# A change to a kernel

A Trainium2 kernel in raw Bass. Each change is traced through the code before it is run; then its result is given, and at the end why.

## The inputs

From the reference program:

~~~python
D_MODEL = 1024
BATCH = 1
SEQ = 256
DEPTH = 1
DEC_BATCH = 1
DEC_SEQ = 1024
PAST_LEN = 128
D_MIX = D_MODEL
POOL_WIDTH = D_MIX // 2
POOL_WINDOWS = (2, 4, 8, 16)
POOL_GROUP = POOL_WIDTH // len(POOL_WINDOWS)
MLSTM_WIDTH = D_MIX - POOL_WIDTH
MLSTM_HEADS = 4
MLSTM_HEAD_DIM = MLSTM_WIDTH // MLSTM_HEADS
CHUNK = 128
N_GATE_COLS = 4 * MLSTM_HEADS
OFF_POOL = 0
OFF_Q = OFF_POOL + POOL_WIDTH
OFF_K = OFF_Q + MLSTM_WIDTH
OFF_V = OFF_K + MLSTM_WIDTH
OFF_O = OFF_V + MLSTM_WIDTH
OFF_G = OFF_O + MLSTM_WIDTH
P_IN = OFF_G + N_GATE_COLS
N_GROUPS = 4
EXPERTS_PER_GROUP = 8
N_EXPERTS = N_GROUPS * EXPERTS_PER_GROUP
TOP_K_INNER = 2
D_EXPERT = D_MODEL // 2
MOE_BLOCK = 128
EPS = 1e-6
kernel_name = "hymba_pool_mlstm_hmoe_encoder"
_drawn_inputs = setup_inputs
def setup_inputs(seed: int = 0) -> dict:
    key = jax.random.key(seed)
    ks = jax.random.split(key, 20)
    f32 = jnp.float32
    nrm = lambda k, shape, s: jax.random.normal(k, shape, f32) * s
    H = MLSTM_HEADS
    i_bias = nrm(ks[6], (DEPTH, 2 * H), 0.1)
    f_bias = jnp.tile(jnp.linspace(3.0, 6.0, H, dtype=f32), 2)[None, :] + nrm(ks[7], (DEPTH, 2 * H), 0.1)
    return {
        "x_prompt": nrm(ks[0], (BATCH, SEQ, D_MODEL), 1.0),
        "x_sample": nrm(ks[1], (DEC_BATCH, DEC_SEQ, D_MODEL), 1.0),
        "norm1_g": 1.0 + nrm(ks[2], (DEPTH, D_MODEL), 0.05),
        "w_in": nrm(ks[3], (DEPTH, D_MODEL, P_IN), D_MODEL ** -0.5),
        "pool_w": nrm(ks[4], (DEPTH, len(POOL_WINDOWS), POOL_GROUP, POOL_GROUP), POOL_GROUP ** -0.5),
        "pool_scale": 1.0 + nrm(ks[5], (DEPTH, POOL_WIDTH), 0.1),
        "gate_b": jnp.concatenate([i_bias, f_bias], axis=-1),
        "head_norm_g": 1.0 + nrm(ks[8], (DEPTH, MLSTM_WIDTH), 0.05),
        "w_out": nrm(ks[9], (DEPTH, D_MIX, D_MODEL), D_MIX ** -0.5),
        "norm2_g": 1.0 + nrm(ks[10], (DEPTH, D_MODEL), 0.05),
        "router_group_w": nrm(ks[11], (DEPTH, D_MODEL, N_GROUPS), D_MODEL ** -0.5),
        "router_group_b": nrm(ks[12], (DEPTH, N_GROUPS), 0.01),
        "router_expert_w": nrm(ks[13], (DEPTH, D_MODEL, N_GROUPS, EXPERTS_PER_GROUP), D_MODEL ** -0.5),
        "router_expert_b": nrm(ks[14], (DEPTH, N_GROUPS, EXPERTS_PER_GROUP), 0.01),
        "expert_w_gate": nrm(ks[15], (DEPTH, N_EXPERTS, D_MODEL, D_EXPERT), D_MODEL ** -0.5),
        "expert_w_up": nrm(ks[16], (DEPTH, N_EXPERTS, D_MODEL, D_EXPERT), D_MODEL ** -0.5),
        "expert_w_down": nrm(ks[17], (DEPTH, N_EXPERTS, D_EXPERT, D_MODEL), D_EXPERT ** -0.5),
        "final_norm_g": 1.0 + nrm(ks[18], (D_MODEL,), 0.05),
    }
def setup_inputs(seed=0):
    import zlib
    import numpy as np
    out = dict(_drawn_inputs(seed))
    spreads = {}
    factors = {'router_group_b': 3.399, 'router_expert_b': 3.554}
    for name, (base, spread) in spreads.items():
        noise = np.random.default_rng([zlib.crc32(name.encode()), seed]).standard_normal(out[name].shape)
        drawn = base * np.exp(spread * noise) if base else spread * noise
        out[name] = __import__('jax').numpy.asarray(drawn.astype(out[name].dtype))
    for name, factor in factors.items():
        out[name] = (out[name] * factor).astype(out[name].dtype)
    return out
~~~

## The kernel

This version passes the check below. Parts that the changes do not touch are left out, as marked.

~~~python
from contextlib import ExitStack
import numpy as np
import concourse.bass as bass
from concourse import mybir
F32 = mybir.dt.float32
F32R = mybir.dt.float32r
BF16 = mybir.dt.bfloat16
I32 = mybir.dt.int32
ALU = mybir.AluOpType
ACT = mybir.ActivationFunctionType
AX = mybir.AxisListType
P = 128
KB = 1024
EPS = 1e-6
MASKED = -1e30
def build(nc, x_prompt, x_sample, norm1_g, w_in, pool_w, pool_scale, gate_b, head_norm_g, w_out,
          norm2_g, router_group_w, router_group_b, router_expert_w, router_expert_b,
          expert_w_gate, expert_w_up, expert_w_down, final_norm_g, y_prompt, y_sample):
    S0, D = x_prompt.shape[1:]
    S1 = x_sample.shape[1]
    T = S0 + S1
    NT = T // P
    C0 = S0 // P
    KD = D // P
    NG = pool_w.shape[1]
    WINDOWS = (2, 4, 8, 16)
    H = head_norm_g.shape[1] // P
    PW, MW = NG * P, H * P
    GR = router_group_w.shape[2]
    EPG = router_expert_w.shape[3]
    E = GR * EPG
    F = expert_w_gate.shape[3]
    KF = F // P
# ... lines 34 to 39 stand in the diff
    list_dram = nc.dram_tensor("row_lists", (CAP * E, 1), I32).ap()
    pooled_dram = nc.dram_tensor("pooledT", (PW, T), F32).ap()
    ogate_dram = nc.dram_tensor("ogateT", (MW, T), F32).ap()
    rows_dram = nc.dram_tensor("gate_rows", (NT, H // 2, 4, 2, P), F32).ap()
# ... lines 44 to 46 left out
    base = (nc.sbuf_base + 63) // 64 * 64
    top = [base]
    def at(name, off, shape, dt):
        return nc.alloc_sbuf_tensor_at(name, shape, dt, offset=off)
    def const(name, shape, dt=F32):
        size = int(np.prod(shape[1:])) * (2 if dt == BF16 else 4)
        off = top[0]
        top[0] += (size + 31) // 32 * 32
        return at(name, off, shape, dt)
    ident = const("ident", [P, P])
# ... lines 57 to 62 stand in the diff
    hgain = const("hgain", [P, H])
    gbias = const("gbias", [64, 2])
# ... lines 65 to 78 left out
    ROWS = top[0]
    inter_rows = const("inter_rows", [P, T])
    negm_rows = const("negm_rows", [P, T])
# ... lines 82 to 87 stand in the diff
    rd21 = const("rd21", [P, NT])
    wts = const("wts", [P, 4, NT])
    chosen = const("chosen", [P, NT, E], BF16)
# ... lines 91 to 104 left out
    pos = [8, 16 + S0]
# ... lines 106 to 125 left out
    W_ST = W0 + 32 * KB
    ROWS2 = ROWS + 5 * KB
    WGT_F, QI_F, WGT_B, QI_B, KEY_B = range(5)
# ... lines 129 to 131 left out
        tile, first, _ = next(x for x in stages[st] if x[1] <= j < x[2])
# ... lines 133 to 143 left out
    def cbuf(name, shape, dt=F32):
        off = c_off[0]
        c_off[0] += (int(np.prod(shape[1:])) * 4 + 31) // 32 * 32
        return at(name, off, shape, dt)
    mix_hi = [at("mix_hi0", W_ST, [P, KD, P], F32R), cbuf("mix_hi1", [P, KD, P], F32R)]
# ... lines 149 to 154 stand in the diff
    sq_c = at("sq_c", X0 + 36 * KB, [P, D], F32)
    assert c_off[0] <= END - 4 * NT * D
# ... lines 157 to 162 left out
    gx = mbuf("gx", [P, 2, D])
# ... lines 164 to 169 left out
    ex_hi = mbuf("ex_hi", [P, 2, KD, P], F32R)
    ex_lo = mbuf("ex_lo", [P, 2, KD, P], F32R)
    ht_hi = mbuf("ht_hi", [P, 2, KF, P], F32R)
    ht_lo = mbuf("ht_lo", [P, 2, KF, P], F32R)
    rows_to = mbuf("rows_to", [P, NT * E + 1], I32)
# ... lines 175 to 180 left out
    psum = nc.alloc_psum_tensor("psum", [P, 8, 512], F32)
# ... lines 182 to 184 left out
    with ctx:
        ctx.enter_context(nc.allow_non_contiguous_dma(reason="one word to a partition"))
        def sem(name):
            return ctx.enter_context(nc.semaphore(name))
        consts_in, g1_in, list_set, rw_done = sem("consts_in"), sem("g1_in"), sem("list_set"), sem("rw_done")
# ... lines 190 to 195 stand in the diff
        sq_done, root_done, xn_done, xt_ready, xhi_done, xlo_done = (
            sem(n) for n in ("sq_done", "root_done", "xn_done", "xt_ready", "xhi_done", "xlo_done"))
# ... lines 198 to 214 left out
        hsum_done, hss_done, hroot_done, hrecip_done, hn_done, hT_ready, mixf_done, mixhi_done, mixlo_done = (
            sem(n) for n in ("hsum_done", "hss_done", "hroot_done", "hrecip_done", "hn_done", "hT_ready", "mixf_done",
                             "mixhi_done", "mixlo_done"))
        out_ready, x1_done, x1root_done, xn2_done, x1T_ready, x1T_done, logits_ready, logits_taken = (
            sem(n) for n in ("out_ready", "x1_done", "x1root_done", "xn2_done", "x1T_ready", "x1T_done", "logits_ready",
# ... lines 220 to 227 stand in the diff
        ehi_done, elo_done, piece_used, no_row, gx_zero, ext_ready, exhi_done, exlo_done = (
            sem(n) for n in ("ehi_done", "elo_done", "piece_used", "no_row", "gx_zero",
# ... lines 230 to 236 left out
        dve_step, act_step = sem("dve_step"), sem("act_step")
        block = ctx.enter_context(nc.Block())
        U, G, U_LAST, O, K, Q, VV = 0, NG - 1, NG, NG + 1, NG + 1 + H, NG + 1 + 2 * H, NG + 1 + 3 * H
        NSL = VV + H
        COL = {U: 0, U_LAST: (NG - 1) * P, Q: PW, K: PW + MW, VV: PW + 2 * MW, O: PW + 3 * MW}
        GATES = PW + 4 * MW
        N_EDGE = sum(w - 1 for w in WINDOWS)
# ... lines 244 to 250 stand in the diff
            for s in range(NS):
                proj += [(kind, first + c, s) for c in range(count)]
# ... lines 253 to 258 stand in the diff
            parts_after.setdefault(max(last_use[x] for x in range(m + 1)) - 1, []).append(m + 4)
# ... lines 260 to 274 left out
        for n, (kind, m, s) in enumerate(proj):
# ... lines 276 to 284 left out
        NU = 2 * NT
# ... lines 286 to 302 left out
        order = sorted(range(NT), key=complete_after)
# ... lines 304 to 310 left out
        N_EARLY = 2 * first_chunks
# ... lines 312 to 322 left out
        def wait(eng, s, value):
            if not isinstance(value, int) or value >= 1:
                eng.wait_ge(s, value)
        def slot_loads(i, b):
            return 8 * i + 16 - 8 * b
# ... lines 328 to 334 stand in the diff
                return c, c, c % NRG, 1
            return 12 * i - 4 + c, (8 + c) % NST, (2 + c) % NRG, i + c // 4
# ... lines 337 to 341 left out
        def _(sp):
# ... lines 343 to 355 left out
                             w_in[0, :, c:c + P].rearrange("(p k) n -> p k n", k=KD)).then_inc(w_load[m % 2], 16)
# ... lines 357 to 363 stand in the diff
                (hgain[:, :], head_norm_g[0].rearrange("(h c) -> c h", c=P)),
# ... lines 365 to 367 left out
                (rbias[:, 0:GR], router_group_b[0:1, :].broadcast_to([P, GR])),
# ... lines 369 to 381 stand in the diff
                        sp.wait_ge(ready, 1)
# ... lines 383 to 444 left out
                sp.dma_start(x1[:, t, :], tokens(t, x_prompt, x_sample)).then_inc(xc_in[i % 2], 16)
# ... lines 446 to 452 stand in the diff
                if i + 2 < N_EARLY and i >= 1:
# ... lines 454 to 494 left out
            def gu_in(i, c):
                w = expert_w_up if c % 2 else expert_w_gate
                kk = 2 * (c // 2)
                piece_in(gu_piece(i, c), w[0, bass.ds(i % E, 1), :, :]
                         .rearrange("a (p k) n -> p (a k) n", k=KD)[:, kk:kk + 2, :], True)
# ... lines 500 to 504 left out
            for c in range(4):
                gu_in(0, c)
            sp.wait_ge(out_ready, NT)
# ... lines 508 to 525 stand in the diff
# ... lines 526 to 542 left out
        def _(pool):
            def x_in_tile(t):
# ... lines 545 to 558 stand in the diff
                    pool.memset(w_st[:, G % 2, :, :], 0.0).then_inc(gate_slot_zero, 1)
            pool.memset(zero_row[:, :], 0.0).then_inc(consts_done, 1)
            pool.memset(onesb[:, :], 1.0).then_inc(consts_done, 1)
# ... lines 562 to 574 left out
            pool.iota(ramp_i[:, 0:EPG], pattern=[[-1, EPG]], base=EPG, channel_multiplier=0).then_inc(pool_step, 1)
            pool.iota(ramp_i[:, EPG:EPG + E], pattern=[[1, E]], base=0, channel_multiplier=0).then_inc(pool_step, 1)
# ... lines 577 to 582 stand in the diff
                dram = ogate_dram if kind == "o" else pooled_dram
# ... lines 584 to 586 left out
            for i in range(NB):
                pool.wait_ge(blk_in[stage_of(i)], stage_signals(stage_of(i), i + 1))
                for d, sign in enumerate((1, -1)):
                    logw = stage_part(stage_of(i), WGT_B if d else WGT_F)
                    ins = pool.affine_select(out=logw, in_=logw, compare_op=ALU.is_ge, fill=MASKED, base=0,
# ... lines 592 to 618 stand in the diff
                    pool.sem_inc(pool_past, 1)
                    rows = row_of[:, b:b + 1]
# ... lines 621 to 624 left out
            def rows_out(i, b):
# ... lines 626 to 630 left out
                pool.indirect_dma_start(
# ... lines 632 to 639 stand in the diff
            rows_in(2, 0)
# ... lines 641 to 653 left out
        def _(pe):
# ... lines 655 to 661 left out
            def x_transposes(t):
                pe.wait_ge(xn_done, t + 1)
                if t >= 2:
                    pe.wait_ge(xlo_done, t - 1)
                for k in range(KD):
                    last = pe.transpose(psum[:, 4 + 2 * (t % 2) + k // 4, (k % 4) * P:(k % 4 + 1) * P],
# ... lines 668 to 679 stand in the diff
# ... lines 680 to 689 left out
            def block_scores(i):
# ... lines 691 to 702 left out
                for hh_ in range(2):
                    last = pe.matmul(psum[:, 4 + i % 4, (2 + hh_) * P:(3 + hh_) * P], kT[:, 2 * pair + hh_, tok],
# ... lines 705 to 717 stand in the diff
# ... lines 718 to 765 left out
            def h_transposes(i):
                pe.wait_ge(hn_done, i + 1)
                if i >= 1:
                    pe.wait_ge(mixf_done, i)
                for k in range(H):
                    last = pe.transpose(psum[:, 4 if i else 2, k * P:(k + 1) * P],
                                        h_fb[:, 0, order[i], k * P:(k + 1) * P], ident[:, :])
                last.then_inc(hT_ready, 1)
# ... lines 774 to 792 left out
            def x1_transposes(t):
                pe.wait_ge(x1_done, t + 1)
                if t >= 1:
                    pe.wait_ge(x1T_done, t)
                for k in range(KD):
                    last = pe.transpose(psum[:, 5 + k // 4, (k % 4) * P:(k % 4 + 1) * P], x1[:, order[t], k:D:KD],
                                        ident[:, :])
                last.then_inc(x1T_ready, 1)
            def router(t):
# ... lines 802 to 808 stand in the diff
                    last = pe.matmul(psum[:, 7, 0:NL], x1T[:, k, :], rw[:, k, :], start=(k == 0), stop=(k == KD - 1))
                last.then_inc(logits_ready, 1)
            def ranks(t):
                pe.wait_ge(chosen_done, t + 1)
                for t2 in range(t):
                    pe.matmul(psum[:, 7, 64:64 + E], onesb[:, :], chosen[:, t2, :], start=(t2 == 0), stop=False)
                pe.matmul(psum[:, 7, 64:64 + E], laterb[:, :], chosen[:, t, :], start=(t == 0),
                          stop=True).then_inc(rank_ready, 1)
# ... lines 817 to 857 stand in the diff
# ... lines 858 to 879 left out
            def step(i, b):
                gate_up(i, b)
# ... lines 882 to 887 stand in the diff
# ... lines 888 to 897 left out
        def _(act):
            steps = [0]
            def link(ins):
                steps[0] += 1
                ins.then_inc(act_step, 1)
                act.wait_ge(act_step, steps[0])
            def w_part(m):
                act.wait_ge(w_load[m % 2], 16 * (m // 2 + 1 + (3 if m >= G and m % 2 == G % 2 else 0)))
                if m >= 4:
                    act.wait_ge(proj_ready, last_use[m - 4])
                act.activation(w_hi[:, m % 4, :, :], w_st[:, m % 2, :, :], ACT.Copy).then_inc(whi_done, 1)
            def x_part(t):
                act.wait_ge(xt_ready, t + 1)
                b = 4 + 2 * (t % 2)
                for half in range(2):
                    ins = act.activation(xT_hi[:, 4 * half:4 * half + 4, t * P:(t + 1) * P],
                                         psum[:, b + half, :].rearrange("p (k n) -> p k n", k=4), ACT.Copy)
                ins.then_inc(xhi_done, 1)
# ... lines 916 to 918 left out
            def gate_columns():
# ... lines 920 to 927 left out
                act.activation(decay[:, :, :], psum[:, 7, 256:256 + 2 * H * NT].rearrange("p (r c) -> p r c", r=2 * H),
# ... lines 929 to 943 stand in the diff
# ... lines 944 to 977 left out
# ... lines 978 to 984 stand in the diff
                    act.wait_ge(x_load[t % 3], 16 * (t // 3 + (t % 3 > 0)))
                act.activation(junk[:, :], x_in[:, t % 3, :], ACT.Square,
                               accum_out=stat[:, 0, t:t + 1]).then_inc(sq_done, 1)
# ... lines 988 to 1001 stand in the diff
# ... lines 1002 to 1010 left out
            def head_squares(i):
                t = order[i]
                act.wait_ge(hsum_done, i + 1)
                for h in range(H):
                    ins = act.activation(h_fb[:, 1, t, h * P:(h + 1) * P], h_fb[:, 0, t, h * P:(h + 1) * P],
                                         ACT.Square, accum_out=hstat[:, 0, i, h:h + 1])
                ins.then_inc(hss_done, 1)
# ... lines 1018 to 1035 left out
            for n in range(NU):
# ... lines 1037 to 1052 left out
                if i is not None:
# ... lines 1054 to 1061 stand in the diff
                act.wait_ge(x1_done, i + 1)
# ... lines 1063 to 1067 left out
            def x1T_part(i):
                act.wait_ge(x1T_ready, i + 1)
                if i >= 1:
                    act.wait_ge(logits_ready, i)
                for half in range(2):
                    ins = act.activation(x1T[:, 4 * half:4 * half + 4, :],
                                         psum[:, 5 + half, :].rearrange("p (k n) -> p k n", k=4), ACT.Copy)
                ins.then_inc(x1T_done, 1)
            def hi_part(piece):
                number, slot, r, loads = piece
# ... lines 1078 to 1097 stand in the diff
                    head_roots(t + 4, t + 5)
                if t + 3 < NT:
                    norm_heads(t + 3)
            act.wait_ge(chosen_done, NT)
# ... lines 1102 to 1112 stand in the diff
                               ACT.Copy).then_inc(hthi_done, 1)
# ... lines 1114 to 1121 left out
            def step(i, b, split=0):
# ... lines 1123 to 1130 left out
                for c in range(4):
                    hi_part(down_piece(i, c))
# ... lines 1133 to 1138 stand in the diff
            for c in range(4):
# ... lines 1140 to 1164 left out
        def _(dve):
            steps = [0]
            def link(ins):
                steps[0] += 1
                ins.then_inc(dve_step, 1)
                dve.wait_ge(dve_step, steps[0])
            def w_part(m):
                dve.wait_ge(whi_done, m + 1)
                dve.tensor_tensor(w_lo[:, m % 4, :, :], w_st[:, m % 2, :, :], w_hi[:, m % 4, :, :].bitcast(F32),
                                  ALU.subtract).then_inc(wlo_done, 1)
            def x_part(t):
                dve.wait_ge(xhi_done, t + 1)
                b = 4 + 2 * (t % 2)
                for half in range(2):
                    k = slice(4 * half, 4 * half + 4)
                    ins = dve.tensor_tensor(xT_lo[:, k, t * P:(t + 1) * P],
                                            psum[:, b + half, :].rearrange("p (k n) -> p k n", k=4),
                                            xT_hi[:, k, t * P:(t + 1) * P].bitcast(F32), ALU.subtract)
                ins.then_inc(xlo_done, 1)
            dve.memset(epsc[:, :], EPS)
            dve.memset(onec[:, :], 1.0).then_inc(small_done, 1)
            for first, width in ((0, 8), (pos[0] + S0, 8), (pos[1] + S1, 8)):
# ... lines 1187 to 1204 stand in the diff
                wait(dve, pooled, g)
# ... lines 1206 to 1241 left out
            def gates_in(s, n):
# ... lines 1243 to 1249 stand in the diff
            def gate_rows():
# ... lines 1251 to 1424 left out
            def route(t):
# ... lines 1426 to 1446 left out
                link(ins)
# ... lines 1448 to 1456 stand in the diff
                dve.tensor_copy(slot_i[:, t, :], slot_f).then_inc(slots_done, 1)
            def lo_part(piece):
                number, slot, r, _ = piece
                dve.wait_ge(ehi_done, number + 1)
                dve.tensor_tensor(e_lo[:, r, :, :], e_st[:, slot, :, :], e_hi[:, r, :, :].bitcast(F32),
                                  ALU.subtract).then_inc(elo_done, 1)
# ... lines 1463 to 1465 left out
            for t in range(NT + 1):
# ... lines 1467 to 1478 left out
# ... lines 1479 to 1490 stand in the diff
            link(dve.tensor_tensor(wts[:, 2, :], wts[:, 0, :], wts[:, 1, :], ALU.mult))
# ... lines 1492 to 1503 stand in the diff
                                  ht_hi[:, b, :, :].bitcast(F32), ALU.subtract).then_inc(htlo_done, 1)
# ... lines 1505 to 1512 left out
            def step(i, b, split=0):
# ... lines 1514 to 1521 left out
                for c in range(4):
                    lo_part(down_piece(i, c))
# ... lines 1524 to 1538 stand in the diff
# ... lines 1539 to 1591 left out
~~~

## The check

Each version is built for the chip and then run in the instruction-level simulator with its race detector on. The run must end, and the outputs must be finite and agree with the reference within bounds. A version can fail by a data race, a semaphore race, a deadlock, NaN or inf, wrong values, a read of memory that it has not written, or a refusal by the build. The simulator fills memory that was never written with NaN and refuses most reads of bytes that still belong to an earlier tile.

## Change 1, to the kernel above

~~~diff
--- before.py
+++ after.py
@@ -34,6 +34,7 @@
     NL = GR + E
     CAP = T
     SEGS = [(0, 512), (512, 512), (1024, 256)]
+    SPANS = SEGS + [(0, 256), (256, 256)]
     assert (NT, KD, NG, H, KF, E) == (10, 8, 4, 4, 4, 32) and D == 1024
     xn2_dram = nc.dram_tensor("xn2_scratch", (2 * T, D), F32).ap()
     y_dram = nc.dram_tensor("expert_rows", (2 * T + P, D), F32).ap()
@@ -57,6 +58,10 @@
     laterb = const("laterb", [P, P], BF16)
     onesb = const("onesb", [P, P], BF16)
     zero_row = const("zero_row", [64, P])
+    slot_ramp = const("slot_ramp", [P, P], BF16)
+    token_parts = const("token_parts", [P, NT, 4], BF16)
+    part_sizes = const("part_sizes", [P, 4])
+    first_row = const("first_row", [P, 1], I32)
     edge = const("edge", [P, NG, 16])
     wpool = const("wpool", [P, NG, P])
     pscale = const("pscale", [P, NG])
@@ -82,6 +87,7 @@
     mixf = at("mixf", ROWS, [P, 2, KD, P], F32)
     rt = at("rt", ROWS + 8 * KB, [P, 512], F32)
     sentinel = at("sentinel", ROWS, [80, E * CAP // 80], I32)
+    slot_ramp_i = at("slot_ramp_i", ROWS + 8 * KB, [P, P + 1], I32)
     mprev = const("mprev", [64, NT])
     mlast = const("mlast", [64, NT])
     rgs = const("rgs", [P, NT, GR])
@@ -149,6 +155,7 @@
     mix_lo = [at("mix_lo0", W_ST + 4 * KB, [P, KD, P], F32R), cbuf("mix_lo1", [P, KD, P], F32R)]
     xn2 = cbuf("xn2", [P, 2, D])
     x1T = cbuf("x1T", [P, KD, P])
+    one_hot_rows = cbuf("one_hot_rows", [P, NT, P], BF16)
     x1 = at("x1", END - 4 * NT * D, [P, NT, D], F32)
     g2_b = at("g2_b", X0 + 72 * KB, [P, D], F32)
     og = at("og", X0 + 20 * KB, [P, 2, H, P], F32)
@@ -190,6 +197,7 @@
         x_load = [sem(f"x_load{i}") for i in range(3)]
         w_load = [sem(f"w_load{i}") for i in range(2)]
         ev_out = [sem(f"ev_out{i}") for i in range(4)]
+        gbias_in = sem("gbias_in")
         small_done, first_load = sem("small_done"), sem("first_load")
         pool_step, consts_done, bias_zero, edges_done, gate_slot_zero = (
             sem(n) for n in ("pool_step", "consts_done", "bias_zero", "edges_done", "gate_slot_zero"))
@@ -220,8 +228,8 @@
                              "logits_taken"))
         xn2_out = [sem(f"xn2_out{i}") for i in range(2)]
         list_out = [sem(f"list_out{i}") for i in range(2)]
-        chosen_done, rank_ready, slots_done, count_ready, rounds_done, wexp_done = (
-            sem(n) for n in ("chosen_done", "rank_ready", "slots_done", "count_ready", "rounds_done", "wexp_done"))
+        chosen_done, rank_ready, slots_done, totals_ready, totals_read, wexp_done = (
+            sem(n) for n in ("chosen_done", "rank_ready", "slots_done", "totals_ready", "totals_read", "wexp_done"))
         e_load = [sem(f"e_load{i}") for i in range(NST)]
         first_rows, later_rows = sem("first_rows"), sem("later_rows")
         gx_load = [sem(f"gx_load{i}") for i in range(2)]
@@ -244,7 +252,7 @@
         N_CONST = 7
         proj, mixer_after = [], {}
         NS = len(SEGS)
-        proj += [("u", U + c, 0) for c in range(NG - 1)]
+        proj += [("u", U + c, NS + half) for half in range(2) for c in range(NG - 1)]
         proj += [("g", G, s) for s in range(NS)]
         proj += [("u", U + c, s) for s in range(1, NS) for c in range(NG - 1)]
         for first, count, kind in ((U_LAST, 1, "u"), (O, H, "o"), (K, H, "k"), (Q, H, "q")):
@@ -253,6 +261,7 @@
                 if kind == "o" and s > 0:
                     mixer_after[len(proj) - count] = (2 * s - 2, 2 * s - 1)
         NPROJ = len(proj)
+        N_FIRST = 2 * (NG - 1)
         last_use = {m: n + 1 for n, (_, m, _) in enumerate(proj)}
         parts_after = {}
         for m in range(NSL - 4):
@@ -328,7 +337,7 @@
         def outs_before(i, b):
             return 8 * i - 8 * b
         def load_half_steps(eng):
-            eng.wait_ge(rounds_done, 1)
+            eng.wait_ge(totals_read, 2)
             return eng.value_load(half_steps[0:1, 0:1], min_val=0, max_val=E // 2 * (NT - 1)) + E // 2
         def gu_piece(i, c):
             if isinstance(i, int) and i == 0:
@@ -357,7 +366,16 @@
             sp.dma_start(x_in[:, 0, :], tokens(0, x_prompt, x_sample)).then_inc(first_load, 16)
             sp.dma_start(g1_b[:, :], norm1_g[0:1, :].broadcast_to([P, D])).then_inc(g1_in, 16)
             slice_in(0)
+            sp.wait_ge(x_load[1], 16)
             slice_in(1)
+            slice_in(2)
+            sp.wait_ge(bias_zero, 1)
+            for d in range(2):
+                for kind in range(2):
+                    c = kind * 2 * H + d * H
+                    sp.dma_start(gbias[32 * d:32 * d + H, kind:kind + 1],
+                                 gate_b[0:1, c:c + H].rearrange("a h -> h a")).then_inc(gbias_in, 16)
+            slice_in(G)
             for dst, src in (
                 (wpool[:, :, :], pool_w[0].rearrange("g c e -> c g e")),
                 (pscale[:, :], pool_scale[0].rearrange("(g c) -> c g", c=P)),
@@ -369,13 +387,7 @@
                 (rbias[:, GR:NL], router_expert_b[0:1].rearrange("a g e -> a (g e)").broadcast_to([P, E])),
             ):
                 sp.dma_start(dst, src).then_inc(consts_in, 16)
-            sp.wait_ge(bias_zero, 1)
-            for d in range(2):
-                for kind in range(2):
-                    c = kind * 2 * H + d * H
-                    sp.dma_start(gbias[32 * d:32 * d + H, kind:kind + 1],
-                                 gate_b[0:1, c:c + H].rearrange("a h -> h a")).then_inc(consts_in, 16)
-            for m in range(2, NSL - 2):
+            for m in range(G + 1, NSL - 2):
                 slice_in(m)
                 for kind, after, ready, rows in ((0, K + 1, rows_ready, negm_rows), (1, Q + 2, inter_done, inter_rows)):
                     if m == after:
@@ -446,7 +458,7 @@
             for i in range(3):
                 block_in(i)
             for i in range(NB):
-                if i == N_EARLY - 1:
+                if i == N_EARLY - 2:
                     for m in (NSL - 2, NSL - 1):
                         slice_in(m)
                 block_out(i)
@@ -508,18 +520,21 @@
             sp.wait_ge(x1root_done, NT)
             for c in range(4, 8):
                 gu_in(0, c)
+            sp.wait_ge(gx_load[0], 16)
+            for c in range(4):
+                gu_in(1, c)
             for i in range(2):
                 sp.wait_ge(list_out[i], 16 * NT)
             blocks = list_dram.rearrange("(r p e) a -> p r (e a)", p=P, e=E)
             sp.dma_start(rows_to[:, 0:E], blocks[:, 0, :]).then_inc(first_rows, 16)
             sp.dma_start(rows_to[:, E:NT * E].rearrange("p (r e) -> p r e", e=E),
                          blocks[:, 1:NT, :]).then_inc(later_rows, 16)
-            def step(i):
-                for c in range(8):
+            def step(i, first=0):
+                for c in range(first, 8):
                     gu_in(i, c)
                 for c in range(4):
                     down_in(down_piece(i, c), i - 1, c)
-            step(1)
+            step(1, first=4)
             step(2)
             step(3)
             n_half = load_half_steps(sp)
@@ -545,14 +560,14 @@
                 if t >= 3:
                     pool.wait_ge(xn_done, t - 2)
                 pool.dma_start(x_in[:, t % 3, :], tokens(t, x_prompt, x_sample)).then_inc(x_load[t % 3], 16)
-            for t in range(1, 3):
-                x_in_tile(t)
+            x_in_tile(1)
             pool.memset(gbias[:, :], 0.0).then_inc(bias_zero, 1)
             pool.memset(ident[:, :], 0.0).then_inc(pool_step, 1)
             pool.wait_ge(pool_step, 1)
             pool.affine_select(out=ident[:, :], in_=ident[:, :], compare_op=ALU.not_equal, fill=1.0, base=0,
                                pattern=[[-1, P]], channel_multiplier=1).then_inc(consts_done, 1)
-            for t in range(3, NT):
+            pool.wait_ge(x_load[1], 16)
+            for t in range(2, NT):
                 x_in_tile(t)
                 if t == 5:
                     pool.wait_ge(wlo_done, G - 1)
@@ -577,6 +592,17 @@
             pool.wait_ge(pool_step, 6)
             pool.tensor_copy(ramp[:, :], ramp_i[:, 0:EPG]).then_inc(consts_done, 1)
             pool.tensor_copy(ebase[:, :], ramp_i[:, EPG:EPG + E]).then_inc(consts_done, 1)
+            pool.iota(slot_ramp_i[:, 0:P], pattern=[[E, P]], base=0, channel_multiplier=0).then_inc(pool_step, 1)
+            pool.iota(slot_ramp_i[:, P:P + 1], pattern=[[0, 1]], base=0, channel_multiplier=1).then_inc(pool_step, 1)
+            pool.wait_ge(pool_step, 8)
+            pool.tensor_copy(slot_ramp[:, :], slot_ramp_i[:, 0:P]).then_inc(pool_step, 1)
+            pool.memset(token_parts[:, :, 3], 1.0).then_inc(pool_step, 1)
+            for i in range(NT):
+                pool.tensor_copy(token_parts[:, i, 0:1], slot_ramp_i[:, P:P + 1])
+                pool.memset(token_parts[:, i, 1:2], float(order[i])).then_inc(pool_step, 1)
+            for part, size in enumerate((1.0, float(P), float(T), -2.0 * T)):
+                pool.memset(part_sizes[:, part:part + 1], size).then_inc(pool_step, 1)
+            pool.wait_ge(pool_step, 24)
             pool.dma_start(list_dram.rearrange("(q n) a -> q (n a)", q=80), sentinel[:, :]).then_inc(list_set, 16)
             for i, (kind, c, s) in enumerate(ring):
                 a, n = SEGS[s]
@@ -592,27 +618,29 @@
                                              pattern=[[0, 2], [sign, P]], channel_multiplier=-sign)
                 ins.then_inc(masked, 1)
             def entries_out(i):
-                pool.wait_ge(slots_done, i + 1)
+                pool.wait_ge(slots_done, 2 * i + 2)
                 for k in range(2):
                     pool.indirect_dma_start(
                         out=list_dram, out_offset=bass.IndirectOffsetOnAxis(ap=slot_i[:, i, k:k + 1], axis=0),
                         in_=rowval[:, k, order[i]:order[i] + 1], in_offset=None).then_inc(list_out[i % 2], 16)
             for i, t in enumerate(order):
+                if i == NT - 2:
+                    pool.wait_ge(hT_ready, NT)
+                    pool.memset(gx[:, :, :], 0.0).then_inc(gx_zero, 1)
+                if i == NT - 1:
+                    entries_out(i - 1)
                 pool.wait_ge(xn2_done, i + 1)
                 for copy in range(2):
                     pool.dma_start(xn2_dram[copy * T + t * P:copy * T + (t + 1) * P, :],
                                    xn2[:, i % 2, :]).then_inc(xn2_out[i % 2], 16)
-                if i >= 1:
+                if 1 <= i < NT - 1:
                     entries_out(i - 1)
-            pool.wait_ge(hT_ready, NT)
-            pool.memset(gx[:, :, :], 0.0).then_inc(gx_zero, 1)
-            entries_out(NT - 1)
             for i in range(2):
                 pool.wait_ge(xn2_out[i], 32 * (NT // 2))
             def rows_in(i, b):
-                wait(pool, ext_ready, i - 1)
+                wait(pool, ext_ready, 2 * i - 2)
                 if isinstance(i, int):
-                    rows = rows_to[:, i:i + 1]
+                    rows = rows_to[:, i:i + 1] if i else first_row[:, :]
                 else:
                     pool.tensor_copy(row_of[:, b:b + 1], rows_to[:, bass.ds(i, 1)]).then_inc(row_picked, 1)
                     pool.wait_ge(row_picked, i - 4)
@@ -632,8 +660,10 @@
                     out=y_dram, out_offset=bass.IndirectOffsetOnAxis(ap=row_to[:, b:b + 1], axis=0),
                     in_=yo[:, b, :], in_offset=None, bounds_check=2 * T - 1, oob_is_err=False).then_inc(y_out[b], 16)
             pool.wait_ge(gx_zero, 1)
+            pool.wait_ge(totals_read, 1)
+            rows_in(0, 0)
+            entries_out(NT - 1)
             pool.wait_ge(first_rows, 16)
-            rows_in(0, 0)
             rows_in(1, 1)
             pool.wait_ge(no_row, 1)
             pool.wait_ge(later_rows, 16)
@@ -668,12 +698,19 @@
                                         xn[:, t % 2, k:D:KD], ident[:, :])
                 last.then_inc(xt_ready, 1)
             pe.wait_ge(consts_done, 1)
-            for t in range(4):
-                x_transposes(t)
-            transposed_after = {0: (4,), 1: (5, 6), 2: (7, 8), 3: (9,)}
+            def keep_warm(count):
+                for _ in range(count):
+                    pe.matmul(psum[:, 3, 0:P], ident[:, :], ident[:, :], start=True, stop=True)
+            keep_warm(8)
+            x_transposes(0)
+            keep_warm(3)
+            x_transposes(1)
+            keep_warm(8)
+            transposed_inside = {0: 2, 1: 3}
+            transposed_after = {2: (4,), 3: (5,), 4: (6,), 5: (7,), 6: (8, 9)}
             def mix_pooled(g):
                 if g == 0:
-                    pe.wait_ge(consts_in, 16 * 12)
+                    pe.wait_ge(consts_in, 16 * 8)
                 pe.wait_ge(pooled, g + 1)
                 for s in range(len(SEGS)):
                     j = 3 * g + s - 4
@@ -705,13 +742,15 @@
                                      qT[:, 2 * pair + hh_, tok], start=True, stop=True)
                 last.then_inc(kq_ready, 1)
             for n, (kind, m, s) in enumerate(proj):
-                a, length = SEGS[s]
+                a, length = SPANS[s]
                 pe.wait_ge(wlo_done, m + 1)
                 pe.wait_ge(xlo_done, (a + length) // P)
                 bank_free(pe, n)
                 for k in range(KD):
                     last = product3(psum[:, n % 4, 0:length], (w_hi[:, m % 4, k, :], w_lo[:, m % 4, k, :]),
                                     (xT_hi[:, k, a:a + length], xT_lo[:, k, a:a + length]), k == 0, k == KD - 1)
+                    if n in transposed_inside and k == KD // 2 - 1:
+                        x_transposes(transposed_inside[n])
                 last.then_inc(proj_ready, 1)
                 for t in transposed_after.get(n, ()):
                     x_transposes(t)
@@ -802,7 +841,7 @@
                 pe.wait_ge(x1T_done, t + 1)
                 if t >= 1:
                     pe.wait_ge(logits_taken, t)
-                    pe.wait_ge(slots_done, t)
+                    pe.wait_ge(slots_done, 2 * t)
                 else:
                     pe.wait_ge(rw_done, 1)
                 for k in range(KD):
@@ -817,41 +856,63 @@
             pe.wait_ge(wolo_done, KD)
             pe.wait_ge(h_done, NU - 1)
             pe.wait_ge(consts_done, N_CONST)
-            for t in range(NT + 1):
+            def keep_busy(count):
+                for n in range(count):
+                    pe.matmul(psum[:, 4, :], mix_hi[1][:, n % KD, :], mix_hi[1][:, 0:4, :], start=True, stop=True)
+            for t in range(NT - 1):
                 if t == 0:
                     out_rows(t, 0, 0, 4)
                     pe.wait_ge(h_done, NU)
                     h_transposes(1)
                     out_rows(t, 0, 4, KD)
-                elif t < NT:
+                else:
                     out_rows(t, 0)
                 if t >= 2:
                     ranks(t - 2)
                 if t >= 1:
                     x1_transposes(t - 1)
-                if t + 2 < NT:
+                if 1 <= t and t + 2 < NT:
                     h_transposes(t + 2)
-                if t < NT:
-                    out_rows(t, 1, 0, 3)
+                out_rows(t, 1, 0, 3)
                 if t >= 1:
                     router(t - 1)
-                if t < NT:
-                    out_rows(t, 1, 3, KD)
+                out_rows(t, 1, 3, KD)
+                if t == 0:
+                    h_transposes(2)
+            out_rows(NT - 1, 0, 0, 4)
+            ranks(NT - 3)
+            x1_transposes(NT - 2)
+            out_rows(NT - 1, 0, 4, KD)
+            router(NT - 2)
+            out_rows(NT - 1, 1)
+            keep_busy(4)
+            x1_transposes(NT - 1)
+            ranks(NT - 2)
+            keep_busy(3)
+            router(NT - 1)
+            keep_busy(18)
             ranks(NT - 1)
-            pe.wait_ge(slots_done, NT)
+            pe.wait_ge(slots_done, 2 * NT - 1)
             for t in range(NT):
-                last = pe.matmul(psum[:, 7, 128:128 + E], onesb[:, :], chosen[:, t, :], start=(t == 0), stop=(t == NT - 1))
-            last.then_inc(count_ready, 1)
+                last = pe.matmul(psum[:, 7, 200:204], one_hot_rows[:, t, :], token_parts[:, t, :], start=(t == 0),
+                                 stop=(t == NT - 1))
+            last.then_inc(totals_ready, 1)
+            for t in range(NT):
+                last = pe.matmul(psum[:, 5, 0:E], onesb[:, :], chosen[:, t, :], start=(t == 0), stop=(t == NT - 1))
+            last.then_inc(totals_ready, 1)
+            keep_busy(20)
             def ex_transposes(i, b):
                 pe.wait_ge(gx_load[b], slot_loads(i, b))
-                wait(pe, exlo_done, i)
-                for k in range(KD):
-                    last = pe.transpose(psum[:, 2 + k // 4, (k % 4) * P:(k % 4 + 1) * P], gx[:, b, k:D:KD], ident[:, :])
-                last.then_inc(ext_ready, 1)
+                wait(pe, exlo_done, 2 * i)
+                for half in range(2):
+                    for k in range(4 * half, 4 * half + 4):
+                        last = pe.transpose(psum[:, 2 + half, (k % 4) * P:(k % 4 + 1) * P], gx[:, b, k:D:KD], ident[:, :])
+                    last.then_inc(ext_ready, 1)
             def gate_up(i, b):
-                pe.wait_ge(exlo_done, i + 1)
                 wait(pe, h_ready, i)
                 for c in range(8):
+                    if c % 4 == 0:
+                        pe.wait_ge(exlo_done, 2 * i + 1 + c // 4)
                     number, _, r, _ = gu_piece(i, c)
                     pe.wait_ge(elo_done, number + 1)
                     for kk in range(2):
@@ -882,6 +943,7 @@
                 ex_transposes(i + 1, 1 - b)
                 down(lambda c: down_piece(i, c), i - 1, 1 - b, turned=i)
             ex_transposes(0, 0)
+            keep_busy(5)
             gate_up(0, 0)
             ex_transposes(1, 1)
             h_turn(0)
@@ -929,15 +991,17 @@
                                ACT.Exp).then_inc(cols_done, 1)
             def take(n):
                 kind, m, s = proj[n]
-                a, length = SEGS[s]
+                a, length = SPANS[s]
                 src = psum[:, n % 4, 0:length]
                 if kind != "g":
                     act.wait_ge(proj_ready, n + 1)
                 if kind == "u":
                     g = min(m, NG - 1)
                     act.wait_ge(pads_zero, 1)
-                    parts = [(0, pos[0], S0), (S0, pos[1], length - S0)] if s == 0 else [(0, pos[1] + a - S0, length)]
+                    parts = [(0, pos[0], S0), (S0, pos[1], length - S0)] if a == 0 else [(0, pos[1] + a - S0, length)]
                     for col, first, w in parts:
+                        if w == 0:
+                            continue
                         ins = act.activation(u_ext[:, g, first:first + w], src[:, col:col + w], ACT.Copy)
                     ins.then_inc(act_took, 1)
                 elif kind == "o":
@@ -978,7 +1042,7 @@
             act.wait_ge(small_done, 1)
             act.activation(stat[:, 1, 0:1], epsc[:, :], ACT.Sqrt).then_inc(root_done, 1)
             act.wait_ge(root_done, 1)
-            for t in range(NT):
+            def x_root(t):
                 if t == 0:
                     act.wait_ge(first_load, 16)
                 else:
@@ -988,14 +1052,27 @@
                 act.wait_ge(sq_done, t + 1)
                 act.activation(stat[:, 1, t:t + 1], stat[:, 0, t:t + 1], ACT.Sqrt, bias=epsc[:, :],
                                scale=1.0 / D).then_inc(root_done, 1)
-                if t >= NT - 2:
-                    take(t - NT + 2)
-                if t >= 1:
-                    x_part(t - 1)
-                if 3 <= t < 7:
-                    w_part(t - 3)
-            x_part(NT - 1)
-            for n in range(2, NPROJ):
+            x_root(0)
+            x_root(1)
+            x_part(0)
+            w_part(0)
+            x_part(1)
+            x_root(2)
+            w_part(1)
+            x_root(3)
+            x_part(2)
+            w_part(2)
+            x_root(4)
+            x_part(3)
+            x_root(5)
+            for t in range(4, NT):
+                take(t - 4)
+                x_part(t)
+                if t == 4:
+                    w_part(3)
+                if t + 2 < NT:
+                    x_root(t + 2)
+            for n in range(N_FIRST, NPROJ):
                 take(n)
                 for i in blocks_after(n):
                     block_weights(i)
@@ -1054,8 +1131,6 @@
                     act.wait_ge(wo_load[i % 2], 16 * (i // 2 + 1))
                     act.activation(wo_hi[:, i, :], w_st[:, i % 2, :, :].rearrange("p k n -> p (k n)"),
                                    ACT.Copy).then_inc(wohi_done, 1)
-                if n == NU - 4:
-                    head_squares(2)
                 if n == NU - 3:
                     mix_hi_part(0)
             def second_root(i):
@@ -1078,20 +1153,23 @@
                 act.wait_ge(e_load[slot], 16 * loads)
                 wait(act, piece_used, number - NRG + 1)
                 act.activation(e_hi[:, r, :, :], e_st[:, slot, :, :], ACT.Copy).then_inc(ehi_done, 1)
+            head_squares(2)
             head_roots(2, 3)
             head_squares(3)
             head_roots(3, 4)
             norm_heads(2)
             for t in range(NT + 1):
+                if t == NT:
+                    x1T_part(t - 1)
                 if t >= 1:
                     second_root(t - 1)
                 if t + 1 < NT:
                     mix_hi_part(t + 1)
-                if t >= 1:
+                if 1 <= t < NT:
                     x1T_part(t - 1)
                 if t == NT:
                     act.wait_ge(xn2_done, NT)
-                    for c in range(6):
+                    for c in range(4):
                         hi_part(gu_piece(0, c))
                 if t + 4 < NT:
                     head_squares(t + 4)
@@ -1102,11 +1180,11 @@
             act.activation(rgs[:, :, :], rgs[:, :, :], ACT.Exp)
             act.activation(rd21[:, :], rd21[:, :], ACT.Exp).then_inc(wexp_done, 1)
             def ex_hi_part(i, b):
-                act.wait_ge(ext_ready, i + 1)
                 for half in range(2):
-                    ins = act.activation(ex_hi[:, b, 4 * half:4 * half + 4, :],
-                                         psum[:, 2 + half, :].rearrange("p (k n) -> p k n", k=4), ACT.Copy)
-                ins.then_inc(exhi_done, 1)
+                    act.wait_ge(ext_ready, 2 * i + 1 + half)
+                    act.activation(ex_hi[:, b, 4 * half:4 * half + 4, :],
+                                   psum[:, 2 + half, :].rearrange("p (k n) -> p k n", k=4),
+                                   ACT.Copy).then_inc(exhi_done, 1)
             def ht_hi_part(i, b):
                 act.wait_ge(ht_ready, i + 1)
                 act.activation(ht_hi[:, b, :, :], psum[:, 6, :].rearrange("p (k n) -> p k n", k=KF),
@@ -1133,6 +1211,8 @@
                 silu(i)
                 ex_hi_part(i + 1, 1 - b)
                 ht_hi_part(i, b)
+            for c in range(4, 6):
+                hi_part(gu_piece(0, c))
             ex_hi_part(0, 0)
             for c in range(6, 8):
                 hi_part(gu_piece(0, c))
@@ -1187,18 +1267,31 @@
                 ins = dve.memset(u_ext[:, :, first:first + width], 0.0)
             ins.then_inc(pads_zero, 1)
             dve.wait_ge(g1_in, 16)
-            for t in range(NT):
+            def x_norm(t):
                 dve.wait_ge(root_done, t + 2)
                 link(dve.reciprocal(stat[:, 1, t:t + 1], stat[:, 1, t:t + 1]))
                 if t >= 2:
                     dve.wait_ge(xt_ready, t - 1)
                 dve.scalar_tensor_tensor(out=xn[:, t % 2, :], in0=x_in[:, t % 3, :], scalar=stat[:, 1, t:t + 1],
                                          in1=g1_b[:, :], op0=ALU.mult, op1=ALU.mult).then_inc(xn_done, 1)
-                if t >= 1:
-                    x_part(t - 1)
-                if 3 <= t < 7:
-                    w_part(t - 3)
-            x_part(NT - 1)
+            x_norm(0)
+            x_norm(1)
+            x_part(0)
+            w_part(0)
+            x_part(1)
+            x_norm(2)
+            w_part(1)
+            x_norm(3)
+            x_part(2)
+            w_part(2)
+            x_part(3)
+            x_norm(4)
+            for t in range(4, NT):
+                if t + 1 < NT:
+                    x_norm(t + 1)
+                x_part(t)
+                if t == 4:
+                    w_part(3)
             def pool_group(g):
                 w = WINDOWS[g]
                 dve.wait_ge(act_took, act_results(last_use[g if g < NG - 1 else U_LAST]))
@@ -1243,7 +1336,7 @@
                 a, length = SEGS[s]
                 dve.wait_ge(proj_ready, n + 1)
                 if s == 0:
-                    dve.wait_ge(consts_in, 16 * 12)
+                    dve.wait_ge(gbias_in, 16 * 4)
                 dve.tensor_scalar(g_i[:, a:a + length], psum[0:64, n % 4, 0:length], gbias[:, 0:1], None, ALU.add)
                 dve.tensor_scalar(g_f[:, a:a + length], psum[64:P, n % 4, 0:length], gbias[:, 1:2], None,
                                   ALU.add).then_inc(gates_took, 1)
@@ -1448,9 +1541,13 @@
                 dve.tensor_tensor(chosen[:, t, :], both[:, 0:E], both[:, E:2 * E], ALU.add).then_inc(chosen_done, 1)
             def list_rows(t):
                 dve.wait_ge(rank_ready, t + 1)
-                wait(dve, slots_done, t)
+                wait(dve, slots_done, 2 * t)
                 link(dve.scalar_tensor_tensor(out=rank, in0=psum[:, 7, 64:64 + E], scalar=float(E), in1=ebase[:, :],
                                               op0=ALU.mult, op1=ALU.add))
+                dve.tensor_copy(token_parts[:, t, 2:3], both[:, E:E + 1])
+                dve.scalar_tensor_tensor(out=one_hot_rows[:, t, :], in0=slot_ramp[:, :], scalar=rank[:, 0:1],
+                                         in1=chosen[:, t, 0:1].broadcast_to([P, P]), op0=ALU.is_equal,
+                                         op1=ALU.mult).then_inc(slots_done, 1)
                 link(dve.tensor_tensor(prod.rearrange("p (k e) -> p k e", k=2), both.rearrange("p (k e) -> p k e", k=2),
                                        rank.unsqueeze(1).broadcast_to([P, 2, E]), ALU.mult))
                 link(dve.tensor_reduce(slot_f, prod.rearrange("p (k e) -> p k e", k=2), AX.X, ALU.add))
@@ -1479,12 +1576,16 @@
                 if t + 4 < NT:
                     head_reciprocal(t + 4, t + 4, t + 5)
             list_rows(NT - 1)
-            dve.wait_ge(count_ready, 1)
-            link(dve.tensor_reduce(rt[0:1, 330:331], psum[0:1, 7, 128:128 + E], AX.X, ALU.max))
+            dve.wait_ge(totals_ready, 1)
+            link(dve.tensor_tensor(rt[:, 324:328], psum[:, 7, 200:204], part_sizes[:, :], ALU.mult))
+            link(dve.tensor_reduce(rt[:, 328:329], rt[:, 324:328], AX.X, ALU.add))
+            dve.tensor_scalar(first_row[:, :], rt[:, 328:329], 2.0 * T, None, ALU.add).then_inc(totals_read, 1)
+            dve.wait_ge(totals_ready, 2)
+            link(dve.tensor_reduce(rt[0:1, 330:331], psum[0:1, 5, 0:E], AX.X, ALU.max))
             link(dve.tensor_scalar(half_steps[0:1, 1:2], rt[0:1, 330:331], -1.0, None, ALU.add))
             link(dve.tensor_scalar(half_steps[0:1, 2:3], half_steps[0:1, 1:2], 7, None, ALU.logical_shift_right))
             dve.tensor_scalar(half_steps[0:1, 0:1], half_steps[0:1, 2:3], 4, None,
-                              ALU.logical_shift_left).then_inc(rounds_done, 1)
+                              ALU.logical_shift_left).then_inc(totals_read, 1)
             dve.wait_ge(wexp_done, 1)
             dve.tensor_scalar(wts[:, 1, :], rd21[:, :], 1.0, None, ALU.add)
             link(dve.tensor_reduce(wts[:, 0, :], rgs[:, :, :], AX.X, ALU.add))
@@ -1492,12 +1593,11 @@
             link(dve.reciprocal(wts[:, 0, :], wts[:, 2, :]))
             link(dve.tensor_tensor(wts[:, 1, :], wts[:, 0, :], rd21[:, :], ALU.mult))
             def ex_lo_part(i, b):
-                dve.wait_ge(exhi_done, i + 1)
                 for half in range(2):
                     k = slice(4 * half, 4 * half + 4)
-                    ins = dve.tensor_tensor(ex_lo[:, b, k, :], psum[:, 2 + half, :].rearrange("p (k n) -> p k n", k=4),
-                                            ex_hi[:, b, k, :].bitcast(F32), ALU.subtract)
-                ins.then_inc(exlo_done, 1)
+                    dve.wait_ge(exhi_done, 2 * i + 1 + half)
+                    dve.tensor_tensor(ex_lo[:, b, k, :], psum[:, 2 + half, :].rearrange("p (k n) -> p k n", k=4),
+                                      ex_hi[:, b, k, :].bitcast(F32), ALU.subtract).then_inc(exlo_done, 1)
             def ht_lo_part(i, b):
                 dve.wait_ge(hthi_done, i + 1)
                 dve.tensor_tensor(ht_lo[:, b, :, :], psum[:, 6, :].rearrange("p (k n) -> p k n", k=KF),
@@ -1524,15 +1624,13 @@
                 hidden(i)
                 ex_lo_part(i + 1, 1 - b)
                 ht_lo_part(i, b)
-            for c in range(2):
+            for c in range(4):
                 lo_part(gu_piece(0, c))
             dve.memset(rows_to[:, NT * E:NT * E + 1], 2 * T).then_inc(no_row, 1)
-            for c in range(2, 6):
+            ex_lo_part(0, 0)
+            for c in range(4, 8):
                 if c == 5:
                     dve.wait_ge(xn2_out[0], 32 * (NT // 2))
-                lo_part(gu_piece(0, c))
-            ex_lo_part(0, 0)
-            for c in range(6, 8):
                 lo_part(gu_piece(0, c))
             for c in range(4):
                 lo_part(gu_piece(1, c))
~~~

### Trace

1. Hunks in order.
 - SPANS appends (0,256) and (256,256).
 - New constants: slot_ramp, token_parts, part_sizes, first_row. slot_ramp_i is laid at ROWS+8 KB.
 - cbuf one_hot_rows, semaphore gbias_in, and totals_ready/totals_read for count_ready/rounds_done.
 - proj: the first u span is cut in two halves; N_FIRST = 6.
 - SP: slice and gbias order, V slices one block earlier, gu_in(1, 0..3) earlier.
 - Pool: x tile order, new tables, entries_out/gx memset order, rows_in(0,0) from first_row.
 - PE: keep_warm in bank 3, transposes inside proj, a new tail, keep_busy in bank 4, totals in banks 7 and 5, half signals.
 - ACT and DVE: start order, half signals, list rows, totals.

2. Does the start deadlock? `N_FIRST = 2 * (NG - 1)` = 6. proj n=0,1,2 is (0,256), n=3,4,5 is (256,256), n=6..8 is g.
 - PE n=0 waits wlo_done 1 and xlo_done 2. ACT does x_root(0), x_root(1), x_part(0), w_part(0), x_part(1); DVE matches, so both arrive.
 - Inside n=0, x_transposes(2) needs xn_done 3 and xlo_done 1. DVE runs x_norm(2) before w_part(1), with root_done 4 from x_root(2).
 - Inside n=1, x_transposes(3) needs xn_done 4: x_norm(3) follows w_part(1), and x_root(3) does not wait on PE.
 - n=2 needs wlo_done 3. SP slice_in(2) reuses slot 0 after part 0 is consumed.

3. Gate slice: ACT w_part(3) waits w_load[1] at 16*(1+1+3) = 80. The slot is zeroed by Pool at t==5, after xn_done 3 and wlo_done 2; both precede w_part(3) on DVE. SP's preceding gbias transfers need only bias_zero, set early by Pool. It closes.

4. Later trips.
 - At t=4, ACT take(0), then x_part(4) with xt_ready 5 after n=2. DVE has x_norm(4) before its loop.
 - A middle trip, t=6: n=4 needs bank 0 freed by take(0), done at t=4; xn_done 7 comes from x_norm(6) in DVE's t=5.
 - t=8: transposes 8 and 9 follow n=6 and need xlo_done 7 and 8 and xn_done 10; x_root(9) ran at t=7.
 - take(5) is at t=9, then the loop continues from 6. No take is lost.

5. u copy: with a=0, length=256 the parts are (0,pos0,256) and (256,pos1,0); `if w == 0: continue` skips the empty one, so `ins` is the first copy. a=256 gives pos[1]+0, width 256. Every column is written.

6. Constants count: the old 12 consts_in transfers lose four, and mix_pooled now waits 16*8. gates_in waits gbias_in at 64. Both agree.

7. x_load[1] at 16 is now waited on by SP and Pool too. Can another increment meet it? Tile 4 is the next on that semaphore, and Pool issues it after its own wait for 16. No.

8. Token arithmetic. slot_ramp is 32*j, at most 4064, seven significant bits, exact in bf16; p ≤ 127 and order ≤ 9 are exact.
 - The rank column for expert 0 is 32*rank, so the one-hot marks slot j.
 - The sum is p + 128*order + T*flag − 2T + 2T for an occupied slot and 2T for an empty one, beyond `bounds_check` 2T−1 as with no_row.
 - Are the pieces indexed alike? token_parts[:, i] uses order[i]; chosen and list_rows use the same i.

9. pool_step: from 6, iotas to 8, ramp 9, ones 10, ten loop signals 20, four sizes 24. `pool.wait_ge(pool_step, 24)` agrees. The unsignalled copies precede a signalled memset on the same queue, a strict FIFO by the Trainium skill's PSUM page.

10. slots_done now rises twice a tile. entries_out waits 2i+2, router 2t, DVE 2t, totals 19 (one_hot of tile 9). The token_parts copy precedes that increment on DVE. rank is read after a link, and chosen is visible through rank_ready.

11. PE tail. ranks(7), x1_transposes(8), router(8), out_rows(9,1), x1_transposes(9), ranks(8), router(9), ranks(9).
 - ACT's x1T_part(9) is moved ahead of second_root(9), needing x1T_ready 10 and logits_ready 9, both issued without second_root(9).
 - router(9) needs slots_done 18 from list_rows(8), which needs ranks(8), already issued. No cycle.

12. Banks. keep_busy writes bank 4; its last reader, for h_transposes(9), is done before mix_hi for tile 9, on which out_rows(9) rests. Totals use bank 7 after slots_done 19, when DVE has read the ranks, and bank 5 after router(9) waited for x1T_done 10. DVE's read of bank 5 precedes exlo_done, on which gate_up waits. The skill's collision rule is satisfied.

13. Pool end. At i=8 it waits hT_ready 10, given by PE in t=7, which needs nothing from Pool's i=8. list_out gets 10 transfers per parity, 16*NT. rows_in(0,0) follows xn2_out, gx_zero and totals_read 1. SP's gx_load[0] wait does not stand in that chain.

14. Half signals: gate_up c=0 waits 2i+1 and uses k 0..3; c=4 waits 2i+2 and uses k 4..7. rows_in(2) waits ext_ready 2. ex_transposes(i) waits exlo_done 2i. Consistent.

15. Overlaid SBUF. slot_ramp_i spans ROWS+8 KB to 8.5 KB, inside negm_rows (5 to 10 KB). Could SP's read of negm_rows overtake Pool's iotas? It waits rows_ready; what gate_rows waits on is left out. Pool's iotas depend on little, so the order in time is likely, but the ordering edge is not printed.

16. keep_busy reads mix_hi[1] after tile 9, while ACT and DVE write e_hi and e_lo. DVE's wait on xn2_out before piece 5 suggests an overlay on the cbuf region, where mix_hi[1] also lies. The offsets are left out, so overlap is not shown. ACT's early pieces drop from six to four.

17. The forecast is a pass, with a data race as the chief risk. The riskiest new access is the first_row gather; `pool.wait_ge(totals_read, 1)` closes it. Steps 15 and 16 stay open only in unprinted lines.

Verdict before the run: it passes the check (chance of passing: 64 in 100).

### Result

The version passed the check.

## Why change 1 passed

A near version failed with a data race:

~~~text
PsumBankConflict: PSUM bank conflict (core 0): DVE READ(psum) and the earlier PE WRITE(psum) both use PSUM bank 7, partitions 0-31, and nothing orders them: the earlier instruction is PE instruction #2757 and engine DVE is only synchronized with PE instructions through #2747.
Prior Instruction I-4479 :  PE Matmult out=[dt.float32@psum_set+3712:[[4096, 128], [1, 32]]] in=[dt.bfloat16@chosen_87_set+288:[[320, 128], [1, 32]], dt.bfloat16@onesb_51_set:[[128, 128], [1, 128]]] start_tensor_calc=False stop_tensor_calc=True tile_size=(128, 128) tile_position=(0, 0)  update:S[totals_ready]++1
[cut]
~~~

From that version to this one:

~~~diff
--- before.py
+++ after.py
@@ -899,5 +899,5 @@
             last.then_inc(totals_ready, 1)
             for t in range(NT):
-                last = pe.matmul(psum[:, 7, 128:128 + E], onesb[:, :], chosen[:, t, :], start=(t == 0), stop=(t == NT - 1))
+                last = pe.matmul(psum[:, 5, 0:E], onesb[:, :], chosen[:, t, :], start=(t == 0), stop=(t == NT - 1))
             last.then_inc(totals_ready, 1)
             keep_busy(20)
@@ -1582,5 +1582,5 @@
             dve.tensor_scalar(first_row[:, :], rt[:, 328:329], 2.0 * T, None, ALU.add).then_inc(totals_read, 1)
             dve.wait_ge(totals_ready, 2)
-            link(dve.tensor_reduce(rt[0:1, 330:331], psum[0:1, 7, 128:128 + E], AX.X, ALU.max))
+            link(dve.tensor_reduce(rt[0:1, 330:331], psum[0:1, 5, 0:E], AX.X, ALU.max))
             link(dve.tensor_scalar(half_steps[0:1, 1:2], rt[0:1, 330:331], -1.0, None, ALU.add))
             link(dve.tensor_scalar(half_steps[0:1, 2:3], half_steps[0:1, 1:2], 7, None, ALU.logical_shift_right))
~~~

The easiest place to break was the tail of the tensor queue, where two reductions follow each other and each raises `totals_ready` by one. After the first, the vector engine passes `dve.wait_ge(totals_ready, 1)` and reads `psum[:, 7, 200:204]`. At that moment the tensor engine may already be running the second group, the `onesb`/`chosen` matmuls, which nothing holds back.

In this version that group writes `psum[:, 5, 0:E]`, so reader and writer are in different banks. Bank 5 is itself free: `router(9)` waited for `x1T_done` 10, after the scalar engine's last read of it, and the vector engine reads the counts only after `dve.wait_ge(totals_ready, 2)`.

The near version wrote the counts to `psum[:, 7, 128:128 + E]`. Its message names bank 7, a matmul at element 3712 of a partition's 4096-element row (7·512 + 128) with 32 columns that updates `totals_ready`, and a vector read synchronised only through an earlier tensor instruction, ten numbers back: the ten matmuls of the group. The columns are disjoint, yet the Trainium skill's PSUM page says that two engines collide on one bank and quadrant whatever the address. The rule comes from that page and the message; the banks come from the code.

The trace in hindsight. The forecast was right. Step 12 decided it: it put the totals in banks 7 and 5, though it argued why each bank was free and never said that the split keeps the vector read of `psum[:, 7, 200:204]` apart from the second group. Step 8's "seven significant bits" holds: 4064 is 127 times 32. Step 9's total of 24 recounts: 6, 8, 9, 10, 20, 24. Step 10's 19 is 2·10 − 1. Steps 15 and 16 rested on left-out lines; the clean run with the race detector settles both doubts for the simulator, not for the chip.

To carry over. When one of two back-to-back matmul groups is signalled early so that another engine can read it, check that the group still running writes a different PSUM bank or quadrant; disjoint columns of one bank and quadrant do not suffice.
